# A change to a kernel

A Trainium2 kernel in raw Bass for eight cores. Each change is traced through the code before it is run; then its result is given, and at the end why.

## The inputs

From the reference program:

~~~python
D_MODEL = 1024
BATCH = 8
SEQ = 2048
DEPTH = 1
DEC_BATCH = 128
DEC_SEQ = 8
PAST_LEN = 16384
PAGE_SIZE = 128
D_CONV = D_MODEL
CONV_WIDTH = 3
POOL_WINDOWS = (2, 4, 8, 16)
N_POOL_GROUPS = len(POOL_WINDOWS)
D_POOL = D_MODEL
POOL_GROUP = D_POOL // N_POOL_GROUPS
POOL_BUF = max(POOL_WINDOWS) - 1
D_FF = 4 * D_MODEL
D_IN_ALL = 3 * D_CONV + D_POOL + 2 * D_MODEL
EPS = 1e-6
kernel_name = "gated_conv_pool_hybrid_step"
def setup_inputs(seed: int = 0) -> dict:
    key = jax.random.key(seed)
    ks = jax.random.split(key, 16)
    n = jax.random.normal
    f32 = jnp.float32
    return {
        "x_prompt": n(ks[0], (BATCH, SEQ, D_MODEL), f32),
        "x_sample": n(ks[1], (DEC_BATCH, DEC_SEQ, D_MODEL), f32),
        "state_conv": n(ks[2], (DEPTH, DEC_BATCH, CONV_WIDTH - 1, D_CONV), f32),
        "state_pool": n(ks[3], (DEPTH, DEC_BATCH, POOL_BUF, D_POOL), f32),
        "g_pre_mix": 1.0 + 0.05 * n(ks[4], (DEPTH, D_MODEL), f32),
        "w_in": n(ks[5], (DEPTH, D_MODEL, D_IN_ALL), f32) * D_MODEL ** -0.5,
        "b_gate": 0.1 * n(ks[6], (DEPTH, 2 * D_MODEL), f32),
        "w_conv": n(ks[7], (DEPTH, CONV_WIDTH, D_CONV), f32) * CONV_WIDTH ** -0.5,
        "w_out_conv": n(ks[8], (DEPTH, D_CONV, D_MODEL), f32) * D_CONV ** -0.5,
        "w_pool_group": n(ks[9], (DEPTH, N_POOL_GROUPS, POOL_GROUP, POOL_GROUP), f32) * POOL_GROUP ** -0.5,
        "pool_scale": 1.0 + 0.05 * n(ks[10], (DEPTH, D_POOL), f32),
        "w_o": n(ks[11], (DEPTH, D_MODEL, D_MODEL), f32) * D_MODEL ** -0.5,
        "g_post_mix": 1.0 + 0.05 * n(ks[12], (DEPTH, D_MODEL), f32),
        "g_pre_mlp": 1.0 + 0.05 * n(ks[13], (DEPTH, D_MODEL), f32),
        "w_up": n(ks[14], (DEPTH, D_MODEL, D_FF), f32) * D_MODEL ** -0.5,
        "w_down": n(ks[15], (DEPTH, D_FF, D_MODEL), f32) * D_FF ** -0.5,
        "g_post_mlp": 1.0 + 0.05 * n(jax.random.fold_in(key, 99), (DEPTH, D_MODEL), f32),
    }
~~~

## The kernel

This version passes the check below. Parts that the changes do not touch are left out, as marked.

~~~python
import numpy as np
from contextlib import ExitStack
import concourse.bass as bass
import concourse.mybir as mybir
from concourse.bass_utils import run_bass_kernel_spmd
F32 = mybir.dt.float32
BF16 = mybir.dt.bfloat16
ALU = mybir.AluOpType
AF = mybir.ActivationFunctionType
SZ = {F32: 4, BF16: 2}
D = 1024
KC = 8
DFF = 4096
EPS = 1e-6
NCORES = 8
POOL_W = (2, 4, 8, 16)
def _prod(xs):
    r = 1
    for x in xs:
        r *= int(x)
    return r
class _Op:
    __slots__ = ("eng", "fn", "deps", "signal", "pos", "dma", "name", "sig", "wait_val")
    def __init__(self, eng, fn, name):
        self.eng = eng
        self.fn = fn
        self.deps = set()
        self.signal = True
        self.pos = None
        self.dma = None
        self.name = name
        self.sig = None
        self.wait_val = None
class Prog:
    ENG = ("pe", "act", "dve", "pool", "sp")
    def __init__(self, nc):
        self.nc = nc
        self.engs = {"pe": nc.tensor, "act": nc.scalar, "dve": nc.vector,
                     "pool": nc.gpsimd, "sp": nc.sync}
        self.streams = {e: [] for e in self.ENG}
        self.recs = {}
        self.dma_cnt = {}
        self.out_dmas = []
# ... lines 44 to 81 left out
    def _acc1(self, op, key, lo, hi, p0, p1, is_write):
# ... lines 83 to 99 left out
        self.recs[key] = new
    def add(self, eng, fn, reads=(), writes=(), signal=True, name="", dma=None):
        op = _Op(eng, fn, name)
        op.signal = signal
        op.dma = dma
# ... lines 105 to 111 left out
        return op
    def dma(self, q, out, in_, semkey, name="", is_output=False, deps=(), **kw):
        cnt = self.dma_cnt.get(semkey, 0) + 16
        self.dma_cnt[semkey] = cnt
        op = self.add(q, lambda e: e.dma_start(out=out, in_=in_, **kw), reads=[in_], writes=[out],
                      name=name, dma=(semkey, cnt))
        op.deps.update(deps)
        if is_output:
            self.out_dmas.append(op)
        return op
    def mm(self, out, lhsT, rhs, start, stop, signal=None, chain=False):
        sig = stop if signal is None else signal
        kw = dict(skip_group_check=True) if chain else {}
        return self.add("pe", lambda e: e.matmul(out, lhsT, rhs, start=start, stop=stop, **kw),
                        reads=[lhsT, rhs], writes=[out], signal=sig, name="mm")
    def tr(self, out, in_, ident, signal=True):
        return self.add("pe", lambda e: e.transpose(out, in_, ident), reads=[in_, ident], writes=[out],
                        signal=signal, name="tr")
    def act(self, out, in_, func, bias=None, scale=None, accum_out=None, name="act"):
        kw = {}
        if bias is not None:
            kw["bias"] = bias
        if scale is not None:
            kw["scale"] = scale
        if accum_out is not None:
            kw["accum_out"] = accum_out
        rd = [in_] + [x for x in (bias, scale) if x is not None and not isinstance(x, (int, float))]
        wr = [out] + ([accum_out] if accum_out is not None else [])
        return self.add("act", lambda e: e.activation(out, in_, func, **kw), reads=rd, writes=wr, name=name)
    def tt(self, eng, out, in0, in1, op, name="tt"):
        return self.add(eng, lambda e: e.tensor_tensor(out, in0, in1, op), reads=[in0, in1], writes=[out], name=name)
    def ts(self, eng, out, in0, s1, s2, op0, op1=None, name="ts"):
        rd = [in0] + [x for x in (s1, s2) if x is not None and not isinstance(x, (int, float))]
        if op1 is None:
            return self.add(eng, lambda e: e.tensor_scalar(out, in0, s1, s2, op0), reads=rd, writes=[out], name=name)
        return self.add(eng, lambda e: e.tensor_scalar(out, in0, s1, s2, op0, op1), reads=rd, writes=[out], name=name)
    def stt(self, eng, out, in0, scalar, in1, op0, op1, name="stt"):
        rd = [in0, in1] + ([scalar] if not isinstance(scalar, (int, float)) else [])
        return self.add(eng, lambda e: e.scalar_tensor_tensor(out, in0, scalar, in1, op0, op1),
                        reads=rd, writes=[out], name=name)
    def copy(self, eng, out, in_, name="copy"):
        if eng == "act":
            return self.act(out, in_, AF.Identity, name=name)
        return self.add(eng, lambda e: e.tensor_copy(out, in_), reads=[in_], writes=[out], name=name)
    def memset(self, eng, out, val, name="memset"):
        return self.add(eng, lambda e: e.memset(out, val), writes=[out], name=name)
    def emit(self, stack):
        nc = self.nc
        sems = {}
        for e in ("pe", "act", "dve", "pool"):
            sems[e] = stack.enter_context(nc.semaphore("s_" + e))
        for k in self.dma_cnt:
            sems[("dma", k)] = stack.enter_context(nc.semaphore("d_" + str(k)))
        fin = _Op("sp", None, "final")
        fin.deps = set(self.out_dmas)
# ... lines 167 to 206 left out
                        ins.then_inc(sems[("dma", op.dma[0])], 16)
# ... lines 208 to 224 left out
T = 2176
NP = 2048
NT = 17
TGS = [(0, 512, "p"), (512, 512, "p"), (1024, 512, "p"), (1536, 512, "p"), (2048, 128, "s")]
HTG = [(0, 1), (2, 3, 4)]
HBASE = [0, 1024]
NSEQ = 16
O_H = 0
O_A = 34816
O_PL = O_A + 18432
O_T = O_PL + 9216
O_SPT = O_T + 24832
O_M = O_SPT + 7680
O_S = O_M + 18432
AR_BYTES = 210112
NCH = 33
O_W = 138432
LOW = 8
O_WPG = O_W + NCH * 2048
class Weights:
    def __init__(self, steps, loads):
        first, last = {}, {}
        for s, st in enumerate(steps):
# ... lines 248 to 269 left out
def build_program():
    nc = bass.Bass("TRN2", target_bir_lowering=False)
    P = Prog(nc)
    def din(name, shape):
        return nc.dram_tensor(name, list(shape), F32, kind="ExternalInput").ap()
    def dout(name, shape):
        return nc.dram_tensor(name, list(shape), F32, kind="ExternalOutput").ap()
# ... lines 277 to 298 left out
    x1_d = nc.dram_tensor("x1_d", [NT, 128, D], F32, kind="Internal").ap()
    def xsrc(i):
        return x_p[i * 128:(i + 1) * 128, :] if i < 16 else x_s[:, :]
    def ydst(i):
        return y_p[i * 128:(i + 1) * 128, :] if i < 16 else y_s[:, :]
    stack = ExitStack()
    with stack:
        sb = lambda name, shape, dt: stack.enter_context(nc.sbuf_tensor(name, shape, dt))
        AR = sb("AR", [128, AR_BYTES // 2], BF16)
        IDB = sb("IDB", [128, 128], BF16)
        CS = sb("CS", [128, 72], F32)
        STT_ = sb("STAT", [128, 64], F32)
        ZO = sb("ZO", [128, KC, 2], F32)
        UO = sb("UO", [128, KC, 15], F32)
        SCT = sb("SCT", [128, KC, 32], F32)
        FAC = sb("FAC", [128, 5, 16], F32)
        PS = stack.enter_context(nc.psum_tensor("PS", [128, 8, 512], F32))
        def arv(off, dt, shape):
            return _view(AR, off, dt, shape)
        HH = [arv(O_H, BF16, [KC, 1024]), arv(O_H + 16384, BF16, [KC, 1152])]
        WPG = arv(O_WPG, BF16, [4, 2, 256])
        def hk(k, a, b):
            hf = 0 if a < 1024 else 1
            return HH[hf][:, k, a - HBASE[hf]:b - HBASE[hf]]
        def h_tile(i):
            hf = 0 if i < 8 else 1
            l = i * 128 - HBASE[hf]
            return HH[hf][:, :, l:l + 128]
# ... lines 327 to 330 left out
        def cs(col, n=1):
            return CS[:, col:col + n]
        stat_ctr = [0]
        def stat():
            i = stat_ctr[0] % 63
            stat_ctr[0] += 1
            return STT_[:, i:i + 1]
        clock = [0]
        bank_used = [0] * 8
        def touch(b):
            clock[0] += 1
            bank_used[b] = clock[0]
        def bank():
            b = min((i for i in range(8) if i not in held), key=lambda i: bank_used[i])
            touch(b)
            return b
        held = set()
        def grab():
            b = bank()
            held.add(b)
            return b
        def drop(b):
            held.discard(b)
            touch(b)
        def bank2():
            b = min(range(0, 8, 2), key=lambda i: max(bank_used[i], bank_used[i + 1]))
            touch(b)
            touch(b + 1)
            return b
        def pair(b):
            return bass.AP(PS, b * 512, [[4096, 128], [1, D]])
        ctr = {}
        def rot(key, n):
            i = ctr.get(key, 0) % n
            ctr[key] = ctr.get(key, 0) + 1
            return i
        def rstd_from(ss):
            P.act(ss, ss, AF.Sqrt, bias=cs(C_EPS), scale=1.0 / D, name="sqrt")
            P.add("dve", lambda e: e.reciprocal(ss, ss), reads=[ss], writes=[ss], name="rstd")
            return ss
        def bcast(v):
            return bass.AP(v.tensor, 0, [[0, 128], [1, D]])
        steps = []
        loads = {}
        def step(w, fn):
            steps.append({"w": w, "f": fn})
        XS = [arv(O_M + i * 4096, F32, [D]) for i in range(11)]
        Z = [arv(O_T + i * 4112, F32, [1028]) for i in range(2)]
        ZX = arv(O_SPT, F32, [1028])
        ZSX = [arv(O_T + 8224 + i * 640, F32, [16, 10]) for i in range(2)]
        XV = [arv(O_T + 9504 + i * 2048, F32, [512]) for i in range(2)]
        TCV = [arv(O_T + 13600 + i * 2048, F32, [512]) for i in range(2)]
        XN = [arv(O_T + 17696 + i * 2048, BF16, [D]) for i in range(3)]
        UC = [arv(O_T + i * 2112, F32, [527]) for i in range(3)]
        S1 = [arv(O_T + 6336 + i * 2048, F32, [512]) for i in range(2)]
        S2 = [arv(O_T + 10432 + i * 2048, F32, [512]) for i in range(2)]
        USX = [arv(O_T + 14528 + i * 1472, F32, [16, 23]) for i in range(2)]
        TMPC = arv(O_T + 17472, F32, [16])
        PB = arv(O_T + 17536, F32, [527])
        QB = arv(O_T + 19648, F32, [527])
        PSX = arv(O_T + 21760, F32, [16, 23])
        QSX = arv(O_T + 23232, F32, [16, 23])
        SPT = arv(O_SPT, F32, [KC, 240])
        o = O_S + 5376
        XR_, MT_, HN_ = [], [], []
        XR_.append([arv(o + i * 4096, F32, [D]) for i in range(3)])
        MT_.append([o + 12288, O_S])
        HN_.append([arv(o + 24576 + i * 2048, BF16, [D]) for i in range(5)])
        GPM = arv(o + 16384, F32, [D])
        GPL = arv(o + 20480, F32, [D])
        XR_.append([arv(76992 + i * 4096, F32, [D]) for i in range(3)])
        MT_.append([68800, O_S])
        HN_.append([arv(b_, BF16, [D]) for b_ in (89280, 91328, 72896, 74944)])
        assert o + 24576 + 5 * 2048 <= O_W + LOW * 2048
        def chunk(key, c):
            base = O_W + (W.window[key] + c) * 2048
            return arv(base, BF16, [KC, 128])
        def block(key):
            return arv(O_W + W.window[key] * 2048, BF16, [KC, 512])
        P.dma("act", CS[:, 0:64], consts, "const")
        xload = {}
        def load_x(i, deps=()):
            xload[i] = P.dma("sp", XS[i % 11], xsrc(i), "x%d" % (i % 11), name="xload", deps=deps)
        IDF = arv(O_T + 9504, F32, [128])
        P.memset("pool", IDF, 0.0)
# ... lines 416 to 424 left out
        def late_setup():
            for g, w in enumerate(POOL_W):
                P.ts("dve", FAC[:, g, :], FAC[:, 4, :], float(w), None, ALU.min)
                P.add("dve", lambda e, g=g: e.reciprocal(FAC[:, g, :], FAC[:, g, :]),
                      reads=[FAC[:, g, :]], writes=[FAC[:, g, :]], name="recip")
                P.ts("dve", FAC[:, g, :], FAC[:, g, :], float(w), None, ALU.mult)
                P.ts("dve", cs(C_PS + 2 * g, 2), cs(C_PS + 2 * g, 2), 1.0 / w, None, ALU.mult)
            P.dma("sp", SCT[:, :, :], st_conv, "stc", name="stload")
        def to_hT(src, i, gcol):
            b = bank()
# ... lines 435 to 441 left out
        def x_norm(i, eng="dve"):
            x = XS[i % 11]
            ss = stat()
            P.act(XN[i % 3], x, AF.Square, accum_out=ss, name="sq")
            rstd_from(ss)
            P.ts(eng, XN[i % 3], x, ss, None, ALU.mult, name="xn")
        def x_tr(i):
            to_hT(XN[i % 3], i, C_GM)
# ... lines 450 to 456 left out
        def a_keys(h, j):
            return [("a", h, j, c) for c in range(3)] if h == 0 else [("a", h, j)]
        def a_mm(j, tg, banks, cols=None, cset=(0, 1, 2)):
            h = 0 if tg < 2 else 1
            c0, n, kind = TGS[tg]
            lo, hi = cols or (0, n)
            for c in cset:
                wt = chunk(("a", 0, j, c), 0) if h == 0 else chunk(("a", h, j), c)
                for k in range(KC):
                    P.mm(PS[:, banks[c], lo:hi], wt[:, k, :], hk(k, c0 + lo, c0 + hi), start=(k == 0), stop=(k == KC - 1))
# ... lines 467 to 501 left out
            def f():
                for fn in pre:
                    fn()
                banks = (bank(), bank(), bank())
                a_mm(j, tg, banks)
                a_ew(j, tg, banks)
                for fn in post:
                    fn()
            step(a_keys(0 if tg < 2 else 1, j), f)
        def warm(n):
            b = bank()
            wide = bass.AP(IDB, 0, [[128, 128], [0, 4], [1, 128]])
            for i in range(n):
                P.mm(PS[:, b, :].rearrange("p (a t) -> p a t", t=128), IDB[:, :], wide, start=True, stop=True,
                     signal=(i == n - 1))
# ... lines 517 to 537 left out
        def head2():
            bk = (bank(), bank(), bank())
            a_mm(1, 0, bk)
            x_norm(4, "pool")
            a_ew(1, 0, bk)
            x_norm(5, "pool")
# ... lines 544 to 566 left out
        for n_ in range(9):
            x_at[n_] = (8 + n_,)
        for n_, (j, tg) in enumerate(order):
# ... lines 570 to 585 left out
        def u_unit(j, tg):
# ... lines 587 to 616 left out
            E = 15 + nn
# ... lines 618 to 640 left out
            if kind == "s":
                P.copy("act", SPT[:, j, :].rearrange("p (s t) -> p s t", t=15), uc[:, :, 8:23])
            elif tg in (1, 3):
                P.copy("act", UO[:, j, :], uc[:, 512:527])
        def m_unit(m, tg):
# ... lines 646 to 667 left out
        def phase_b(h):
            tgs = HTG[h]
            for j in range(2):
                for tg in tgs:
                    step([("u", h, 0)], lambda j=j, tg=tg: u_unit(j, tg))
            for g in range(4):
                for mm_ in range(2):
                    m = 2 * g + mm_
                    for tg in tgs:
                        def f(m=m, tg=tg, g=g, mm_=mm_):
                            m_unit(m, tg)
                            if g < 3:
                                u_unit(2 * g + 2 + mm_, tg)
                        step([("m", h, m)] + ([("u", h, g + 1)] if g < 3 else []), f)
        for nh in range(2):
            loads[("o", nh)] = dict(n=4, at=LOW + 4 * nh)
        O_KEYS = [("o", 0), ("o", 1)]
        def s_buf(i):
            v = 0 if i < 8 else 1
            return (XR_[v][i % 3], arv(MT_[v][i % 2], F32, [D]), arv(MT_[v][i % 2], BF16, [D]),
                    HN_[v][i % len(HN_[v])])
        def load_xr(i):
            P.dma("sp", s_buf(i)[0], xsrc(i), "xr%d" % (i % 3), name="xreload")
        s_bank = {}
        x1_store = {}
        def s_mm(i):
            l = i * 128 - HBASE[0 if i < 8 else 1]
            b2 = bank2()
            for nh in range(2):
                wo = block(("o", nh))
                for k in range(KC):
                    P.mm(PS[:, b2 + nh, :], mgT[:, k, l:l + 128], wo[:, k, :], start=(k == 0), stop=(k == KC - 1))
            s_bank[i] = b2
        def s_b1(i):
            b2 = s_bank.pop(i)
            pm = pair(b2)
            ss = stat()
            xr, mt, mtj, hn = s_buf(i)
            P.act(mtj, pm, AF.Square, accum_out=ss, name="sq_mix")
            rstd_from(ss)
            P.stt("dve", mt, pm, ss, GPM, ALU.mult, ALU.mult, name="mixn")
            touch(b2)
            touch(b2 + 1)
            P.tt("pool", xr, mt, xr, ALU.add, name="x1")
        def s_b2(i):
            x1, mt, mtj, hn = s_buf(i)
            x1_store[i] = P.dma("sp", x1_d[i, :, :], x1, "x1s%d" % (i % 3), name="x1store")
            ss = stat()
            P.act(hn, x1, AF.Square, accum_out=ss, name="sq_x1")
            rstd_from(ss)
            P.stt("dve", hn, x1, ss, GPL, ALU.mult, ALU.mult, name="hn")
            if i + 3 < NT and (i >= 8 or i + 3 < 8):
                load_xr(i + 3)
            dst = h_tile(i)
            key = "ts%d" % (i % 6)
            cnt = P.dma_cnt[key] = P.dma_cnt.get(key, 0) + 16
            P.add("sp", lambda e: e.dma_start_transpose(out=dst, in_=hn), reads=[hn], writes=[dst], name="xpose",
                  dma=(key, cnt))
        def b0_first():
            P.dma("sp", SPT[:, :, :], st_pool, "stp", name="stload")
            P.dma("sp", GPM, bcast(g_post_mix), "gpm")
            P.dma("sp", GPL, bcast(g_pre_mlp), "gpl")
            for i in range(3):
                load_xr(i)
        n0 = len(steps)
        phase_b(0)
        f0 = steps[n0]["f"]
        steps[n0]["f"] = lambda: (b0_first(), f0())
        for j in range(8):
            for n_, tg in enumerate(HTG[1]):
                pre, post, w = [], [], a_keys(1, j)
                if n_ == 0:
                    post = [lambda j=j: s_mm(j)]
                    post += [lambda j=j: s_b1(j)]
                    w = w + O_KEYS
                elif n_ == 1:
                    post = [lambda j=j: s_b2(j)]
                a_unit(j, tg, pre, post)
                steps[-1]["w"] = w
        n1 = len(steps)
        phase_b(1)
        n_b = len(steps)
        def b_last():
            P.dma("sp", ncp, ZO[:, :, :], "so0", is_output=True)
            P.dma("sp", npp, UO[:, :, :], "so1", is_output=True)
            P.dma("sp", ncs, SCT[:, :, :], "so2", is_output=True)
            P.dma("sp", nps, SPT[:, :, :], "so3", is_output=True)
        HT = [list(range(0, 8)), list(range(8, 16))]
        SMP = 16
        mlp_loads = {}
        def at_step(s, fn):
            mlp_loads.setdefault(s, []).append(fn)
        O_Y = 100352
        W0, W1, W2, W3 = (144576 + i * 16384 for i in range(4))
        LAY = [
            dict(ts=118784, u=[100352 + i * 2048 for i in range(9)],
                 raw=[171200 + i * 6144 for i in range(3)], a22=[189632 + i * 2048 for i in range(4)],
                 ws=[[197824 + e * 6144 + i * 2048 for i in range(3)] for e in range(2)], s1=None,
                 b=[W0, W2, W1, W3], t1=[116736 + i * 4096 for i in range(4)],
                 cr2=[133120 + i * 2048 for i in range(4)], cl2=[67584 + i * 2048 for i in range(4)]),
            dict(ts=O_Y, u=[W1 + i * 2048 for i in range(8)] + [189632],
                 raw=[W3, W3 + 6144, W0], a22=[W3 + 12288, W3 + 14336, W0 + 6144, W0 + 8192],
                 ws=[[W2 + e * 6144 + i * 2048 for i in range(3)] for e in range(2)], s1=[W0 + 10240, 191680],
                 b=[116736, W1, W3, W2], t1=[W0 + i * 4096 for i in range(4)],
                 cr2=[16384 + i * 2048 for i in range(4)], cl2=[24576 + i * 2048 for i in range(4)]),
        ]
        GPO = arv(0, F32, [D])
        XL = [arv(4096 + i * 4096, F32, [D]) for i in range(2)]
        SMT = arv(12288, F32, [D])
        SA = arv(133120, BF16, [32, 128])
        JUNK = arv(141312, BF16, [D])
        hf2 = [slice(0, 512), slice(512, 1024)]
        def act_at(u, q, n=1):
            v = arv(O_A + (u // 8) * 32768 + q * 8192 + (u % 8) * 1024, BF16, [n * 512])
            return v
        def hq(half, q):
            return HH[half][:, 4 * (q // 2):4 * (q // 2) + 4, (q % 2) * 512:(q % 2) * 512 + 512]
        def ts_at(half, i):
            return arv(LAY[half]["ts"] + i * 4096, BF16, [4, 512])
        T_1, T_2, T_3, T_4 = range(4)
        def h_sums(half):
            t1, t2, t3, t4 = (ts_at(half, i) for i in range(4))
            P.tt("dve", t1, hq(half, 1), hq(half, 0), ALU.subtract, name="hs")
            P.tt("dve", t2, hq(half, 3), t1, ALU.subtract, name="hs")
            P.tt("dve", t3, hq(half, 3), hq(half, 1), ALU.subtract, name="hs")
            P.tt("dve", t4, hq(half, 2), t2, ALU.subtract, name="hs")
        def up_raw(half, b, i):
            L = LAY[half]
            off = L["raw"][b % 3] + i * 2048 if i < 3 else L["a22"][b % 4]
            return arv(off, BF16, [8, 128])
        def up_s(half, b, i):
            L = LAY[half]
            if i == 1:
                return up_raw(half, b, 2) if L["s1"] is None else arv(L["s1"][b % 2], BF16, [8, 128])
            return arv(L["ws"][b % 2][{2: 0, 3: 1, 4: 2}[i]], BF16, [8, 128])
        def load_up(half, b):
            L = LAY[half]
            P.dma("pool", arv(L["raw"][b % 3], BF16, [3072]), w_up3[b], "ur%d" % (b % 3), name="wload")
            P.dma("pool", arv(L["a22"][b % 4], BF16, [1024]), w_up1[b], "ua%d" % (b % 4), name="wload")
        def up_sums(half, b):
            a11, a12, a21, a22 = (up_raw(half, b, i) for i in range(4))
            s1, s2, s3, s4 = (up_s(half, b, i) for i in (1, 2, 3, 4))
            P.tt("dve", s3, a11, a21, ALU.subtract, name="ws")
            P.tt("dve", s1, a21, a22, ALU.add, name="ws")
            P.tt("dve", s2, s1, a11, ALU.subtract, name="ws")
            P.tt("dve", s4, a12, s2, ALU.subtract, name="ws")
        def up_mm(half, b, e, bk, wt, src, start):
            for k in range(4):
                P.mm(PS[:, bk, :], wt[:, 4 * e + k, :], src[:, k, :], start=(start and k == 0),
                     stop=(k == 3), chain=True)
        ub = {}
        def ubuf(half, kind, b, e):
            u = 2 * b + e
            base, n = {"p": (0, 2), "q": (2, 3), "c": (5, 2), "t": (7, 2)}[kind]
            return arv(LAY[half]["u"][base + u % n], F32, [512])
        def relu_sq(eng, dst, x):
            if eng == "act":
                P.act(x, x, AF.Relu, name="relu")
                P.act(dst, x, AF.Square, name="rsq")
            else:
                P.stt(eng, dst, x, 0.0, x, ALU.max, ALU.mult, name="rsq")
        def up_old(half, b, part):
            for e in range(2):
                u = 2 * b + e
                bb = ub[(half, "b", u)]
                if part == 6:
                    up_mm(half, b, e, bb, up_s(half, b, 2), ts_at(half, T_2), False)
                elif part == 7:
                    up_mm(half, b, e, bb, up_s(half, b, 3), ts_at(half, T_3), False)
                else:
                    up_mm(half, b, e, bb, up_raw(half, b, 3), ts_at(half, T_4), False)
            for e in range(2):
                u = 2 * b + e
                bb = ub[(half, "b", u)]
                if part == 6:
                    c = ubuf(half, "c", b, e)
                    P.tt("dve", c, PS[:, bb, :], c, ALU.add, name="C12")
                elif part == 7:
                    q = ubuf(half, "q", b, e)
                    P.tt("dve", q, PS[:, bb, :], q, ALU.add, name="C22")
                else:
                    P.act(ubuf(half, "t", b, e), PS[:, bb, :], AF.Relu, name="C21")
                    drop(bb)
        def up_fin(half, b, part):
            for e in range(2):
                u = 2 * b + e
                if part == 6:
                    relu_sq("act", act_at(u, 2), ubuf(half, "c", b, e))
                elif part == 7:
                    relu_sq("dve", act_at(u, 3), ubuf(half, "q", b, e))
                elif part == 4:
                    t = ubuf(half, "t", b, e)
                    P.tt("pool", act_at(u, 1), t, t, ALU.mult, name="sq21")
                else:
                    relu_sq("dve", act_at(u, 0), ubuf(half, "p", b, e))
        def up_new(half, b, part):
            for e in range(2):
                u = 2 * b + e
                if part == 1:
                    bk = ub[(half, "b", u)] = grab()
                    up_mm(half, b, e, bk, up_raw(half, b, 0), hq(half, 0), True)
                elif part == 5:
                    bk = ub[(half, "c", u)] = grab()
                    up_mm(half, b, e, bk, up_s(half, b, 1), ts_at(half, T_1), True)
                elif part == 2:
                    bk = ub[(half, "a", u)] = grab()
                    up_mm(half, b, e, bk, up_raw(half, b, 1), hq(half, 2), True)
                else:
                    up_mm(half, b, e, ub[(half, "c", u)], up_s(half, b, 4), hq(half, 3), False)
            for e in range(2):
                u = 2 * b + e
                if part == 1:
                    P.copy("act", ubuf(half, "p", b, e), PS[:, ub[(half, "b", u)], :], name="p1")
                elif part == 5:
                    P.copy("act", ubuf(half, "q", b, e), PS[:, ub[(half, "c", u)], :], name="p5")
                elif part == 2:
                    p = ubuf(half, "p", b, e)
                    bk = ub[(half, "a", u)]
                    P.tt("dve", p, PS[:, bk, :], p, ALU.add, name="C11")
                    drop(bk)
                else:
                    bk = ub[(half, "c", u)]
                    P.copy("act", ubuf(half, "c", b, e), PS[:, bk, :], name="p53")
                    drop(bk)
        def up_sample(b):
            bk = bank()
            for fi in range(4):
                e, second = fi // 2, fi % 2
                for k in range(KC):
                    wt = up_raw(1, b, 2 * second + k // 4)
                    P.mm(PS[:, bk, fi * 128:(fi + 1) * 128], wt[:, 4 * e + k % 4, :], hk(k, 2048, 2176),
                         start=(k == 0), stop=(k == KC - 1), signal=(fi == 3 and k == KC - 1))
            t = ubuf(1, "t", b, 0)
            P.act(t, PS[:, bk, :], AF.Relu, name="relu_s")
            touch(bk)
            P.tt("pool", SA[:, 4 * b:4 * b + 4, :], t.rearrange("p (a c) -> p a c", c=128),
                 t.rearrange("p (a c) -> p a c", c=128), ALU.mult, name="sq_s")
        def up_step(half, p, extra=()):
            o, n = (p - 1 if p > 0 else None), (p if p < 8 else None)
            fill = list(extra)
            if o is not None:
                up_old(half, o, 6)
            if n is not None:
                up_new(half, n, 1)
            elif fill:
                fill.pop(0)()
            if o is not None:
                up_fin(half, o, 6)
                up_old(half, o, 7)
                up_fin(half, o, 7)
            if n is not None:
                up_new(half, n, 5)
            elif fill:
                fill.pop(0)()
            if o is not None:
                up_old(half, o, 4)
                up_fin(half, o, 4)
            if n is not None:
                if n + 1 < 8:
                    up_sums(half, n + 1)
                up_new(half, n, 2)
                up_fin(half, n, 2)
                up_new(half, n, 3)
                if half == 1:
                    up_sample(n)
            for fn in fill:
                fn()
        dn = {}
        def bq(half, q, u, n=1):
            return arv(LAY[half]["b"][q] + u * 1024, BF16, [n * 512])
        def y_at(u, n=1):
            return arv(O_Y + u * 1024, BF16, [n * 512])
        def load_dn(half, q, pieces=range(4)):
            for pc in pieces:
                P.dma("pool", bq(half, q, 4 * pc, 4), w_dn[q, pc], "dn%d_%d" % (q, pc), name="wload")
        def load_xl(i):
            P.dma("sp", XL[i % 2], x1_d[i, :, :], "xl%d" % (i % 2), name="x1load", deps=[x1_store[i]])
        def d_mm(bk, lhs, i, rhs, us, start, stop, sig):
            for u in us:
                P.mm(PS[:, bk, :], lhs(u)[:, i * 128:(i + 1) * 128], rhs(u), start=(start and u == us[0]),
                     stop=(stop and u == us[-1]), signal=(sig and u == us[-1]), chain=True)
        A_ = [lambda u, q=q: act_at(u, q) for q in range(4)]
        def d_smp(half, bk, odd, q, pc, start, stop):
            us = range(4 * pc, 4 * pc + 4)
            for u in us:
                P.mm(PS[:, bk, :], SA[:, 2 * u + odd, :], bq(half, q, u), start=(start and u == us[0]),
                     stop=(stop and u == us[-1]), signal=(u == us[-1]))
        def d_p1(half, pc):
            if pc == 0:
                dn["b"] = [grab() for _ in range(4)]
                if half == 1:
                    dn["sl"] = grab()
            us = range(4 * pc, 4 * pc + 4)
            for i in range(4):
                d_mm(dn["b"][i], A_[0], i, lambda u: bq(half, 0, u), us, pc == 0, pc == 3, pc == 3 or i == 3)
            if half == 1:
                d_smp(half, dn["sl"], 0, 0, pc, pc == 0, False)
            if pc == 3:
                for i in range(4):
                    P.copy("act", t1v(half, i, 0), PS[:, dn["b"][i], :], name="p1")
        def t1v(half, i, side=None):
            off = LAY[half]["t1"][i]
            return arv(off, F32, [D]) if side is None else arv(off + side * 2048, F32, [512])
        def a_sum(out_q, in0, in1, op):
            for g in range(2):
                P.tt("dve", out_q(8 * g, 8), in0(8 * g, 8), in1(8 * g, 8), op, name="as")
        def aq(q):
            return lambda u, n: act_at(u, q, n)
        def b_sum(half, out, in0, in1, op, pieces=range(4)):
            for pc in pieces:
                P.tt("dve", bq(half, out, 4 * pc, 4), bq(half, in0, 4 * pc, 4), bq(half, in1, 4 * pc, 4), op, name="bs")
        def out_tile(half, i, x, xl, ydst_):
            ss = stat()
            P.act(JUNK, x, AF.Square, accum_out=ss, name="sq_mlp")
            rstd_from(ss)
            P.stt("dve", x, x, ss, GPO, ALU.mult, ALU.mult, name="mlpn")
            P.tt("pool", x, x, xl, ALU.add, name="y")
            P.dma("sp", ydst_, x, "y%d" % (i % 4), name="ystore", is_output=True)
        def d0(half):
            a_sum(lambda u, n: y_at(u, n), aq(2), aq(3), ALU.add)
            a_sum(aq(2), aq(0), aq(2), ALU.subtract)
            if half == 0:
                P.dma("sp", GPO, bcast(g_post_mlp), "gpo")
            for i in (0, 1) if half == 0 else (SMP, 9):
                load_xl(i)
        def d1(half):
            b_sum(half, 0, 1, 0, ALU.subtract)
            a_sum(aq(0), lambda u, n: y_at(u, n), aq(0), ALU.subtract)
            n = 4 if half == 0 else 3
            dn["a"] = [grab() for _ in range(n)]
            for pc in range(4):
                us = range(4 * pc, 4 * pc + 4)
                if half == 1:
                    d_smp(half, dn["sl"], 1, 2, pc, False, pc == 3)
                    if pc == 3:
                        P.copy("act", SMT[:, hf2[0]], PS[:, dn["sl"], :], name="sl")
                for i in range(n):
                    d_mm(dn["a"][i], A_[1], i, lambda u: bq(half, 2, u), us, pc == 0, pc == 3, pc == 3)
            if half == 1:
                dn["a"].append(dn["sl"])
                d_mm(dn["sl"], A_[1], 3, lambda u: bq(half, 2, u), range(16), True, True, True)
            for i in range(4):
                x = t1v(half, i, 0)
                P.tt("dve", x, PS[:, dn["a"][i], :], x, ALU.add, name="C11")
                drop(dn["a"][i])
        def cr2v(half, i):
            return arv(LAY[half]["cr2"][i], F32, [512])
        def cl2v(half, i):
            return arv(LAY[half]["cl2"][i], F32, [512])
        def d2(half):
            a_sum(aq(1), aq(1), aq(0), ALU.subtract)
            n = 4 if half == 0 else 3
            dn["c"] = [grab() for _ in range(n)]
            if half == 1:
                dn["sr"] = grab()
            for pc in range(4):
                us = range(4 * pc, 4 * pc + 4)
                for i in range(n):
                    d_mm(dn["c"][i], y_at, i, lambda u: bq(half, 0, u), us, pc == 0, pc == 3, pc == 3)
                if half == 1:
                    d_smp(half, dn["sr"], 0, 1, pc, pc == 0, False)
            for i in range(n):
                P.copy("act", cr2v(half, i), PS[:, dn["c"][i], :], name="p5")
        def d3(half):
            b_sum(half, 1, 3, 1, ALU.subtract) if half == 0 else None
            n = 4 if half == 0 else 3
            if half == 0:
                b_sum(half, 0, 3, 0, ALU.subtract)
                b_sum(half, 2, 2, 0, ALU.subtract)
            for pc in range(4):
                us = range(4 * pc, 4 * pc + 4)
                if half == 1:
                    d_smp(half, dn["sr"], 1, 3, pc, False, pc == 3)
                    if pc == 3:
                        P.copy("act", SMT[:, hf2[1]], PS[:, dn["sr"], :], name="sr")
                        drop(dn["sr"])
                for i in range(n):
                    d_mm(dn["c"][i], A_[1], i, lambda u: bq(half, 3, u), us, False, pc == 3, pc == 3)
            for i in range(n):
                P.copy("act", t1v(half, i, 1), PS[:, dn["c"][i], :], name="p53")
                drop(dn["c"][i])
            if half == 1:
                k5, k3 = grab(), grab()
                d_mm(k5, y_at, 3, lambda u: bq(half, 0, u), range(16), True, True, True)
                d_mm(k3, A_[1], 3, lambda u: bq(half, 3, u), range(16), True, True, True)
                P.copy("act", cr2v(half, 3), PS[:, k5, :], name="p5")
                b_sum(half, 0, 3, 0, ALU.subtract)
                x = t1v(half, 3, 1)
                P.tt("dve", x, PS[:, k3, :], cr2v(half, 3), ALU.add, name="p53")
                drop(k5)
                drop(k3)
                b_sum(half, 1, 3, 1, ALU.subtract)
                b_sum(half, 2, 2, 0, ALU.subtract)
                out_tile(half, 0, SMT, XL[0], ydst(SMP))
                load_xl(HT[half][0])
        def d4(half):
            for pc in range(4):
                us = range(4 * pc, 4 * pc + 4)
                for i in range(4):
                    d_mm(dn["b"][i], A_[0], i, lambda u: bq(half, 0, u), us, False, pc == 3, pc == 3)
            for i in range(4):
                x = t1v(half, i, 1)
                P.tt("dve", x, PS[:, dn["b"][i], :], x, ALU.add, name="C12")
            if half == 0:
                h_sums(1)
        def d5(half):
            tl = HT[half]
            for i in range(4):
                d_mm(dn["b"][i], A_[2], i, lambda u: bq(half, 1, u), range(16), False, True, True)
                t = tl[i]
                out_tile(half, i, t1v(half, i), XL[t % 2], ydst(t))
                load_xl(tl[i + 2])
                x = cr2v(half, i)
                P.tt("dve", x, PS[:, dn["b"][i], :], x, ALU.add, name="C22")
                s0 = dn[("s0", i)] = stat()
                P.act(JUNK[:, hf2[0]], x, AF.Square, accum_out=s0, name="sq_r")
                P.ts("dve", s0, s0, 1.0 / D, EPS, ALU.mult, ALU.add, name="s0e")
                P.tt("dve", x, x, GPO[:, hf2[1]], ALU.mult, name="gp1")
            if half == 0:
                up_sums(1, 0)
        def d6(half):
            tl = HT[half]
            for i in range(4):
                bk = dn["b"][i]
                d_mm(bk, A_[3], i, lambda u: bq(half, 2, u), range(16), False, True, True)
                t = tl[4 + i]
                xl = XL[t % 2]
                s0, s1 = dn[("s0", i)], stat()
                xs = [cl2v(half, i), cr2v(half, i)]
                P.act(JUNK[:, hf2[0]], PS[:, bk, :], AF.Square, accum_out=s1, name="sq_l")
                P.act(s1, s1, AF.Sqrt, bias=s0, scale=1.0 / D, name="sqrt_l")
                P.tt("dve", xs[0], PS[:, bk, :], GPO[:, hf2[0]], ALU.mult, name="gp0")
                drop(bk)
                P.add("dve", lambda e, s1=s1: e.reciprocal(s1, s1), reads=[s1], writes=[s1], name="rstd")
                for hh, q in ((0, "sp"), (1, "act" if t == HT[1][-1] else "sp")):
                    P.stt("dve", xs[hh], xs[hh], s1, xl[:, hf2[hh]], ALU.mult, ALU.add, name="yl")
                    P.dma(q, ydst(t)[:, hf2[hh]], xs[hh], "yl%d_%d" % (hh, i), name="ystore", is_output=True)
                if i < 2:
                    load_xl(tl[6 + i])
        tiles2 = list(range(8, NT))
        for n_, i in enumerate(tiles2):
            def fn(n_=n_, i=i):
                if n_ == 0:
                    b_last()
                    for t in range(8, 11):
                        load_xr(t)
                s_mm(i)
                if n_ > 0:
                    s_b2(i - 1)
                s_b1(i)
                if n_ == 6:
                    h_sums(0)
            step(O_KEYS, fn)
        at_step(n_b, lambda: load_up(0, 0))
        at_step(n_b + 2, lambda: load_up(0, 1))
        for half in range(2):
            for p in range(9):
                def fn(half=half, p=p):
                    if half == 0 and p == 0:
                        s_b2(NT - 1)
                        up_sums(0, 0)
                    if p == 8:
                        up_step(half, p, [lambda pc=pc: d_p1(half, pc) for pc in range(4)])
                    else:
                        up_step(half, p)
                s_ = len(steps)
                step([], fn)
                if p + 2 < 8 and (half == 0 or p + 2 >= 2):
                    at_step(s_, lambda half=half, p=p: load_up(half, p + 2))
                if half == 0:
                    if p == 4:
                        at_step(s_, lambda: load_dn(0, 0))
                    if p == 7:
                        at_step(s_, lambda: load_dn(0, 2))
                    if p == 8:
                        at_step(s_, lambda: load_dn(0, 1))
                else:
                    if p == 4:
                        at_step(s_, lambda: load_dn(1, 0))
                    if p == 8:
                        at_step(s_, lambda: load_dn(1, 2))
            for n_, df in enumerate((d0, d1, d2, d3, d4, d5, d6)):
                def fn(df=df, half=half):
                    df(half)
                s_ = len(steps)
                step([], fn)
                if n_ == 0:
                    if half == 0:
                        at_step(s_, lambda: load_dn(0, 3))
                    else:
                        at_step(s_, lambda: (load_dn(1, 1), load_dn(1, 3)))
                if n_ == 4 and half == 0:
                    at_step(s_, lambda: load_up(1, 0))
                    at_step(s_, lambda: load_up(1, 1))
        W = Weights(steps, loads)
        srcs = {}
        for h in range(2):
            for j in range(8):
                srcs[("a", h, j)] = w_a[j]
                srcs[("m", h, j)] = w_m[j]
# ... lines 1168 to 1174 left out
        wl = {}
        def issue(key, deps=()):
            n, c = loads[key]["n"], W.window[key]
            src = srcs[key]
            dst = arv(O_W + c * 2048, BF16, [n, 1024]) if len(src.shape) == 3 else arv(O_W + c * 2048, BF16, [n * 1024])
            wl[key] = P.dma("pool", dst, src, "w%d_%d" % (c, n), name="wload", deps=deps)
        for i in range(4):
            load_x(i)
        pending = []
        def flush(n):
            for key in pending[:n]:
                issue(key)
                if key == ("a", 0, 2, 2):
                    for i in range(4, 8):
                        load_x(i, [wl[("a", 0, 1, 1)]] if i == 4 else ())
            del pending[:n]
        for s, st in enumerate(steps):
            for _, key in W.at.get(s, ()):
                if key in [("a", 0, 1, 2), ("a", 0, 2, 0), ("a", 0, 2, 1), ("a", 0, 2, 2)]:
                    pending.append(key)
                    continue
                deps = ()
                if key == ("a", 0, 0, 0):
                    deps = [xload[0]]
                elif key == ("a", 0, 3, 0):
                    deps = [xload[5]]
                issue(key, deps)
                if key == ("a", 0, 3, 2):
                    for i in range(8, 11):
# ... lines 1204 to 1211 left out
_NC_CACHE = {}
def kernel(**inputs):
# ... lines 1214 to 1221 left out
    xv_, b_, c_, u_, gc_, gp_ = (cols(s) for s in range(6))
# ... lines 1223 to 1252 left out
    R = res.results
# ... lines 1254 to 1262 left out
~~~

## The check

Each version is built for the chip and then run in the instruction-level simulator with its race detector on. The run must end, and the outputs must be finite and agree with the reference within bounds. A version can fail by a data race, a semaphore race, a deadlock, NaN or inf, wrong values, a read of memory that it has not written, or a refusal by the build. The simulator fills memory that was never written with NaN and refuses most reads of bytes that still belong to an earlier tile.

## Change 1, to the kernel above

~~~diff
--- before.py
+++ after.py
@@ -398,7 +398,7 @@
         HN_.append([arv(o + 24576 + i * 2048, BF16, [D]) for i in range(5)])
         GPM = arv(o + 16384, F32, [D])
         GPL = arv(o + 20480, F32, [D])
-        XR_.append([arv(76992 + i * 4096, F32, [D]) for i in range(3)])
+        XR_.append([arv(b_, F32, [D]) for b_ in (143360, 147456, 76992, 81088, 85184, 55296)])
         MT_.append([68800, O_S])
         HN_.append([arv(b_, BF16, [D]) for b_ in (89280, 91328, 72896, 74944)])
         assert o + 24576 + 5 * 2048 <= O_W + LOW * 2048
@@ -684,10 +684,10 @@
         O_KEYS = [("o", 0), ("o", 1)]
         def s_buf(i):
             v = 0 if i < 8 else 1
-            return (XR_[v][i % 3], arv(MT_[v][i % 2], F32, [D]), arv(MT_[v][i % 2], BF16, [D]),
+            return (XR_[v][i % 3 if i < 8 else (i - 8) % 6], arv(MT_[v][i % 2], F32, [D]), arv(MT_[v][i % 2], BF16, [D]),
                     HN_[v][i % len(HN_[v])])
         def load_xr(i):
-            P.dma("sp", s_buf(i)[0], xsrc(i), "xr%d" % (i % 3), name="xreload")
+            P.dma("sp", s_buf(i)[0], xsrc(i), "xr%d" % (i % 6), name="xreload")
         s_bank = {}
         x1_store = {}
         def s_mm(i):
@@ -711,13 +711,14 @@
             P.tt("pool", xr, mt, xr, ALU.add, name="x1")
         def s_b2(i):
             x1, mt, mtj, hn = s_buf(i)
-            x1_store[i] = P.dma("sp", x1_d[i, :, :], x1, "x1s%d" % (i % 3), name="x1store")
+            x1_store[i] = P.dma("sp", x1_d[i, :, :], x1, "x1s%d" % (i % 6), name="x1store")
             ss = stat()
             P.act(hn, x1, AF.Square, accum_out=ss, name="sq_x1")
             rstd_from(ss)
             P.stt("dve", hn, x1, ss, GPL, ALU.mult, ALU.mult, name="hn")
-            if i + 3 < NT and (i >= 8 or i + 3 < 8):
-                load_xr(i + 3)
+            nx = i + 3 if i < 8 else i + 6
+            if (i < 8 and nx < 8) or (i >= 8 and nx < NT):
+                load_xr(nx)
             dst = h_tile(i)
             key = "ts%d" % (i % 6)
             cnt = P.dma_cnt[key] = P.dma_cnt.get(key, 0) + 16
@@ -747,6 +748,14 @@
         n1 = len(steps)
         phase_b(1)
         n_b = len(steps)
+        def after(s, fn):
+            f = steps[s]["f"]
+            steps[s]["f"] = lambda: (f(), fn())
+        def b_tail():
+            b_last()
+            for t in range(8, 13):
+                load_xr(t)
+        after(n_b - 7, b_tail)
         def b_last():
             P.dma("sp", ncp, ZO[:, :, :], "so0", is_output=True)
             P.dma("sp", npp, UO[:, :, :], "so1", is_output=True)
@@ -772,7 +781,8 @@
                  cr2=[16384 + i * 2048 for i in range(4)], cl2=[24576 + i * 2048 for i in range(4)]),
         ]
         GPO = arv(0, F32, [D])
-        XL = [arv(4096 + i * 4096, F32, [D]) for i in range(2)]
+        XLB = dict(enumerate((4096, 8192, 12288, 43008, 47104, 75776, 79872, 38912,
+                              8192, 43008, 47104, 75776, 79872, 34816, 38912, 67584, 4096)))
         SMT = arv(12288, F32, [D])
         SA = arv(133120, BF16, [32, 128])
         JUNK = arv(141312, BF16, [D])
@@ -785,12 +795,13 @@
         def ts_at(half, i):
             return arv(LAY[half]["ts"] + i * 4096, BF16, [4, 512])
         T_1, T_2, T_3, T_4 = range(4)
-        def h_sums(half):
+        def h_sums(half, which=range(4)):
             t1, t2, t3, t4 = (ts_at(half, i) for i in range(4))
-            P.tt("dve", t1, hq(half, 1), hq(half, 0), ALU.subtract, name="hs")
-            P.tt("dve", t2, hq(half, 3), t1, ALU.subtract, name="hs")
-            P.tt("dve", t3, hq(half, 3), hq(half, 1), ALU.subtract, name="hs")
-            P.tt("dve", t4, hq(half, 2), t2, ALU.subtract, name="hs")
+            for o_, a_, b_ in [((t1, hq(half, 1), hq(half, 0)), (t2, hq(half, 3), t1),
+                                (t3, hq(half, 3), hq(half, 1)), (t4, hq(half, 2), t2))[i] for i in which]:
+                P.tt("dve", o_, a_, b_, ALU.subtract, name="hs")
+        for n_, d_ in enumerate((6, 5, 3, 2)):
+            after(n_b - d_, lambda n_=n_: h_sums(0, [n_]))
         def up_raw(half, b, i):
             L = LAY[half]
             off = L["raw"][b % 3] + i * 2048 if i < 3 else L["a22"][b % 4]
@@ -902,7 +913,8 @@
             touch(bk)
             P.tt("pool", SA[:, 4 * b:4 * b + 4, :], t.rearrange("p (a c) -> p a c", c=128),
                  t.rearrange("p (a c) -> p a c", c=128), ALU.mult, name="sq_s")
-        def up_step(half, p, extra=()):
+        def up_step(half, p, extra=(), mid=()):
+            mid = list(mid)
             o, n = (p - 1 if p > 0 else None), (p if p < 8 else None)
             fill = list(extra)
             if o is not None:
@@ -911,6 +923,8 @@
                 up_new(half, n, 1)
             elif fill:
                 fill.pop(0)()
+            if mid:
+                mid.pop(0)()
             if o is not None:
                 up_fin(half, o, 6)
                 up_old(half, o, 7)
@@ -919,6 +933,8 @@
                 up_new(half, n, 5)
             elif fill:
                 fill.pop(0)()
+            if mid:
+                mid.pop(0)()
             if o is not None:
                 up_old(half, o, 4)
                 up_fin(half, o, 4)
@@ -940,8 +956,11 @@
         def load_dn(half, q, pieces=range(4)):
             for pc in pieces:
                 P.dma("pool", bq(half, q, 4 * pc, 4), w_dn[q, pc], "dn%d_%d" % (q, pc), name="wload")
-        def load_xl(i):
-            P.dma("sp", XL[i % 2], x1_d[i, :, :], "xl%d" % (i % 2), name="x1load", deps=[x1_store[i]])
+        def xl_at(i):
+            return arv(XLB[i], F32, [D])
+        def load_xl(*ts):
+            for i in ts:
+                P.dma("sp", xl_at(i), x1_d[i, :, :], "xl%d" % (i % 8 if i < 16 else 8), name="x1load", deps=[x1_store[i]])
         def d_mm(bk, lhs, i, rhs, us, start, stop, sig):
             for u in us:
                 P.mm(PS[:, bk, :], lhs(u)[:, i * 128:(i + 1) * 128], rhs(u), start=(start and u == us[0]),
@@ -988,8 +1007,7 @@
             a_sum(aq(2), aq(0), aq(2), ALU.subtract)
             if half == 0:
                 P.dma("sp", GPO, bcast(g_post_mlp), "gpo")
-            for i in (0, 1) if half == 0 else (SMP, 9):
-                load_xl(i)
+            load_xl(*((0, 1, 2) if half == 0 else (SMP, 8)))
         def d1(half):
             b_sum(half, 0, 1, 0, ALU.subtract)
             a_sum(aq(0), lambda u, n: y_at(u, n), aq(0), ALU.subtract)
@@ -1058,9 +1076,9 @@
                 drop(k3)
                 b_sum(half, 1, 3, 1, ALU.subtract)
                 b_sum(half, 2, 2, 0, ALU.subtract)
-                out_tile(half, 0, SMT, XL[0], ydst(SMP))
-                load_xl(HT[half][0])
+                out_tile(half, 0, SMT, xl_at(SMP), ydst(SMP))
         def d4(half):
+            load_xl(*((3, 4, 5, 6) if half == 0 else (9, 10, 11, 12)))
             for pc in range(4):
                 us = range(4 * pc, 4 * pc + 4)
                 for i in range(4):
@@ -1072,11 +1090,11 @@
                 h_sums(1)
         def d5(half):
             tl = HT[half]
+            load_xl(*((7,) if half == 0 else (13, 14, 15)))
             for i in range(4):
                 d_mm(dn["b"][i], A_[2], i, lambda u: bq(half, 1, u), range(16), False, True, True)
                 t = tl[i]
-                out_tile(half, i, t1v(half, i), XL[t % 2], ydst(t))
-                load_xl(tl[i + 2])
+                out_tile(half, i, t1v(half, i), xl_at(t), ydst(t))
                 x = cr2v(half, i)
                 P.tt("dve", x, PS[:, dn["b"][i], :], x, ALU.add, name="C22")
                 s0 = dn[("s0", i)] = stat()
@@ -1091,7 +1109,7 @@
                 bk = dn["b"][i]
                 d_mm(bk, A_[3], i, lambda u: bq(half, 2, u), range(16), False, True, True)
                 t = tl[4 + i]
-                xl = XL[t % 2]
+                xl = xl_at(t)
                 s0, s1 = dn[("s0", i)], stat()
                 xs = [cl2v(half, i), cr2v(half, i)]
                 P.act(JUNK[:, hf2[0]], PS[:, bk, :], AF.Square, accum_out=s1, name="sq_l")
@@ -1102,32 +1120,28 @@
                 for hh, q in ((0, "sp"), (1, "act" if t == HT[1][-1] else "sp")):
                     P.stt("dve", xs[hh], xs[hh], s1, xl[:, hf2[hh]], ALU.mult, ALU.add, name="yl")
                     P.dma(q, ydst(t)[:, hf2[hh]], xs[hh], "yl%d_%d" % (hh, i), name="ystore", is_output=True)
-                if i < 2:
-                    load_xl(tl[6 + i])
         tiles2 = list(range(8, NT))
         for n_, i in enumerate(tiles2):
             def fn(n_=n_, i=i):
                 if n_ == 0:
-                    b_last()
-                    for t in range(8, 11):
-                        load_xr(t)
+                    load_xr(13)
                 s_mm(i)
-                if n_ > 0:
-                    s_b2(i - 1)
                 s_b1(i)
+                if n_ > 1:
+                    s_b2(i - 2)
                 if n_ == 6:
-                    h_sums(0)
+                    up_sums(0, 0)
             step(O_KEYS, fn)
-        at_step(n_b, lambda: load_up(0, 0))
-        at_step(n_b + 2, lambda: load_up(0, 1))
+        at_step(n_b - 2, lambda: load_up(0, 0))
+        at_step(n_b + 1, lambda: load_up(0, 1))
         for half in range(2):
             for p in range(9):
                 def fn(half=half, p=p):
-                    if half == 0 and p == 0:
-                        s_b2(NT - 1)
-                        up_sums(0, 0)
                     if p == 8:
-                        up_step(half, p, [lambda pc=pc: d_p1(half, pc) for pc in range(4)])
+                        up_step(half, p, [lambda pc=pc: d_p1(half, pc) for pc in range(4)],
+                                [lambda: None, lambda: load_dn(1, 1, (0, 1, 2))] if half == 1 else ())
+                    elif half == 0 and p == 0:
+                        up_step(half, p, mid=[lambda: s_b2(NT - 2), lambda: s_b2(NT - 1)])
                     else:
                         up_step(half, p)
                 s_ = len(steps)
@@ -1137,8 +1151,10 @@
                 if half == 0:
                     if p == 4:
                         at_step(s_, lambda: load_dn(0, 0))
+                    if p == 6:
+                        at_step(s_, lambda: load_dn(0, 2, (0, 1)))
                     if p == 7:
-                        at_step(s_, lambda: load_dn(0, 2))
+                        at_step(s_, lambda: load_dn(0, 2, (2, 3)))
                     if p == 8:
                         at_step(s_, lambda: load_dn(0, 1))
                 else:
@@ -1155,7 +1171,7 @@
                     if half == 0:
                         at_step(s_, lambda: load_dn(0, 3))
                     else:
-                        at_step(s_, lambda: (load_dn(1, 1), load_dn(1, 3)))
+                        at_step(s_, lambda: (load_dn(1, 1, (3,)), load_dn(1, 3)))
                 if n_ == 4 and half == 0:
                     at_step(s_, lambda: load_up(1, 0))
                     at_step(s_, lambda: load_up(1, 1))
~~~

### Trace

1. Hunks, in order.
 - `XR_[1]`: six buffers, at 143360, 147456, 76992, 81088, 85184 and 55296.
 - `s_buf`, `load_xr`, `x1store`: index `(i-8) % 6`, DMA keys `i % 6`, reload distance 6 for the second half.
 - `after`, `b_tail`: outputs and loads of x tiles 8 to 12 move to the end of step n_b-7.
 - `XLB`: one address per tile. `SMT` stays at 12288.
 - `h_sums(0)` is split over steps n_b-6, -5, -3, -2.
 - `up_step` gains `mid`; `load_xl` takes several tiles, keys `xl0..8`.
 - d0, d4, d5 load more; d3 and d6 load none.
 - tiles2 loop: `s_b2` lags by two, `up_sums(0,0)` at n_ 6, `load_up` earlier.
 - `load_dn` for (0,2) and (1,1) goes in pieces.

2. Addresses: O_PL 53248, O_T 62464, O_SPT 87296, O_M 94976, O_S 113408, o 118784. `XR_[0]` is 118784 to 131072, `MT_[0][0]` 131072, GPM 135168, GPL 139264 to 143360, `HN_[0]` 143360 to 153600. The arena does not grow.

3. Does `b_tail` run before the last state is produced? phase_b(1) has three steps per m. The last `u_unit` is j=7, g=2, mm_=1, in steps n_b-9 to n_b-7. `after` runs after that f, so UO and SPT are complete. `load_xr(12)` writes 85184 to 89280, over SPT's first bytes, and follows `P.dma("sp", nps, SPT...)` in program order; `reads=[in_], writes=[out]` gives the tracker the overlap. `b_last` is defined after `b_tail`, but is looked up at the call. Closed.

4. Does anything still use the loaded addresses in steps n_b-6 to n_b-1? 76992 is O_T+14528, the USX/PB/QB scratch of `u_unit`, finished. 143360 and 147456 are `HN_[0]`, last used by `s_b2(7)` before n1, below O_W+8*2048 = 154816. 55296 is in the O_PL region, but tile 13 goes there only at n_b. `m_unit` is left out; its scratch is not printed.

5. Are the early `h_sums(0)` inputs final and its outputs free? It reads HH[0], whose last transpose comes from `s_b2(7)` before n1; phase_b(1) uses the other half. Outputs 118784 to 135168 are `XR_[0]` and `MT_[0][0]`, both dead. t2 reads t1 one step later and t4 reads t2 later still. Each call passes its own `[n_]`. Closed.

6. Reload loop. Tiles 8 to 12 take slots 0 to 4, and 13 takes slot 5 at n_b. At i=10, `s_b2(8)` stores slot 0, squares it, then loads 14 into it; i=11 loads 15, i=12 loads 16 into slot 2. Tile 13 gives nx=19, no load. Each load precedes its `s_b1`. `s_b2(14)` runs at i=16, and the `mid` list of `up_step(0,0)` runs 15 and 16, so none is missed. MT (i%2) is consumed inside `s_b1`; HN_[1] (i%4) is protected by tracked transposes.

7. Do the `mid` tiles lose data to `up_new`? That step writes u buffers from 100352 to 118784 and act q0 at 34816. Tiles 15 and 16 sit at 147456 and 76992, with HN at 74944 and 89280. No overlap. act q1 reaches 75776 only for u=8, much later, with the x1 store tracked. HH[1] is not read in half 0's up products. Closed.

8. Can DMA keys overlap in flight? `xr0` serves 0, 6, 12; `xr2` serves 2, 8, 14. Every earlier load is consumed by the Pool add whose result SP stored before the later load. `x1s0`: 0, 6, 12. Store 6 has no reload, but `h_sums(0)` overwrites its buffer, so DVE waits for it, and store 12 follows DVE's mixn(12) through Pool. Store 7 and 13, and 5 and 11, go the same way; 8 and 14 are separated by the reload of slot 0. `ts4`: transposes 4 and 10 are ordered by `h_sums(0)` reading HH[0]. `xl0`: 0 then 8, and load 8 waits for the Pool reader of tile 1 at 8192, which follows the reader of tile 0. The Trainium skill's DMA page warns that two DMAs in flight on one semaphore can satisfy a wait early; here each predecessor has been observed first.

9. XL addresses. In d0(0), 4096 to 16384 is HH[0], dead after p=7. In d4, 43008 to 51200 and 75776 to 83968 are exactly act q1, whose last reader is d3's `A_[1]`. In d5, 38912, 34816 and 67584 lie in act q0, last read by d4. For half 0, cl2 spans 67584 to 75776, and tile 7 is at 38912, outside. For half 1, cl2 is at 24576, so tile 15 at 67584 is clear. Tile 2 at 12288 is consumed in d5(0), before d1(1) writes SMT there. Tiles 0-3 and 8-11 are loaded before d5 uses them; 4-7 and 12-15 before d6. Tile 16 at 4096 is read in d3(1). Closed.

10. `load_dn(1,1,(0,1,2))` writes W1, 160960 to 173248: u[0] to u[5]. It runs as the second `mid` of p=8, after `up_fin` 6 (c) and 7 (q); p was finished in p=7. u[6] and u[7] wait for piece 3 in d0. `load_dn(0,2,(0,1))` writes 160960 to 169152, below raw[0] at 171200; pieces 2 and 3 stay at p=7, when block 6's raw pieces are consumed. Closed.

11. `load_up(0,0)` at n_b-2 writes 171200 to 177344 and 189632 to 191680, that is chunks 16 to 18 and 25. Could the window of `("m",1,7)`, read until n_b-1, be there? The body of `Weights` is left out, so its placement cannot be formed; the "o" blocks are at chunks 8 to 15, outside. `up_sums(0,0)` at n_b+6 writes 197824 to 203968 and the third piece of raw slot 0 (175296 to 177344), after m's end. `load_up(0,1)` at n_b+1 lies after every m step.

12. Do the early up sums or added semaphores break a limit? The sums are the same bf16 DVE operands as before. About thirteen DMA keys are added; the 256 semaphores on the core in the Trainium skill's overview, of which some are reserved, leave apparent room, though the count of `w` keys is not printed.

13. No printed line shows a fault. The riskiest access is `load_up(0,0)` at n_b-2 against the last m weights, followed by the x loads at n_b-7 against unseen `m_unit` scratch; either would give wrong values. For the visible part, the riskiest is tiles 3-6 over act q1, closed by d3 being the last reader of `A_[1]`. The forecast is a pass.

Verdict before the run: it passes the check (chance of passing: 80 in 100).

### Result

The version passed the check. It also gave the right result on a Trainium2 chip.

## Why change 1 passed

A near version failed with a semaphore race:

~~~text
SemaphoreRace: Pool (I-10181) waits for semaphore $219 d_xl0 >= 32, which can be met by SP (I-10424) (incremented it to 32) and also by SP (I-10426) (incremented it to 48): on hardware the wait may pass after either.
~~~

From that version to this one:

~~~diff
--- before.py
+++ after.py
@@ -961,5 +961,5 @@
         def load_xl(*ts):
             for i in ts:
-                P.dma("sp", xl_at(i), x1_d[i, :, :], "xl%d" % (i % 8), name="x1load", deps=[x1_store[i]])
+                P.dma("sp", xl_at(i), x1_d[i, :, :], "xl%d" % (i % 8 if i < 16 else 8), name="x1load", deps=[x1_store[i]])
         def d_mm(bk, lhs, i, rhs, us, start, stop, sig):
             for u in us:
~~~

The place most likely to break was the completion count for tile 16. In the second half `load_xl(*((0, 1, 2) if half == 0 else (SMP, 8)))` issues tiles 16 and 8 back to back on SP, into different buffers (4096 and 8192), so the data does not order them. With the near version's `i % 8`, tiles 0, 16 and 8 all post to `d_xl0`: 16, 32 and 48. The Pool add of `out_tile(half, 0, SMT, xl_at(SMP), ydst(SMP))` needs tile 16 and waits for 32. The message names that wait and both increments; by the running count in `dma`, the one to 32 is tile 16's and the one to 48 is tile 8's.

The rule is in the message and in the Trainium skill's DMA page: two DMAs in flight on one semaphore can meet a wait before the awaited data has landed. `i % 8 if i < 16 else 8` gives tile 16 `xl8` alone. Only tiles 0 and 8 remain on `xl0`, and load 8 overwrites tile 1's buffer at 8192, so it waits for a Pool read that follows the read of tile 0.

The kernel before the change loaded `(SMP, 9)` on two keys, and issued tile 8 only after the sample's `out_tile`.

The trace in hindsight. The forecast was right. One line of step 1 is false: d5 does not load more. Its loop issued four loads before the change, and it now issues one in the first half and three in the second; d0 loads more only in the first half. No later step rests on that line. Step 8 decided it: it cites the shared-semaphore warning and closes `xl0` through tile 1's buffer at 8192. It does not say that tile 16 has a key of its own, nor that 16 and 8 are issued together, so the decisive line is only noted in step 1 as "keys `xl0..8`"; step 13 ranks other accesses as riskiest. Step 11 rested on the left-out body of `Weights`, and step 4 on the left-out `m_unit`. The pass settles in the simulator the doubts about `load_up(0, 0)` at n_b-2 and the early x loads; the chip run gave the right result.

To carry over. When DMA loads are spread over keys by an index modulo, list for each key the loads in issue order and show that the next one's increment is ordered after the wait for the earlier one's count, or after the increments which that wait counts. Check especially an odd tile, such as 16 under `i % 8`, that lands on the key of a neighbour issued right after it.
